# A change to a kernel

A Trainium2 kernel in raw Bass. Each change is traced through the code before it is run; then its result is given, and at the end why.

## The inputs

From the reference program:

~~~python
D_MODEL = 2048
BATCH = 1
SEQ = 256
DEPTH = 1
GRID_W = 64
D_ATTN = D_MODEL // 2
HEAD_DIM = 128
N_ATTN_HEADS = D_ATTN // HEAD_DIM
WIN_R = 8
WIN_C = 16
D_REC = D_MODEL - D_ATTN
REC_BLOCKS = 8
REC_BLOCK_W = D_REC // REC_BLOCKS
CONV_W = 4
C_RG = 8.0
D_IN_PROJ = 3 * D_ATTN + 2 * D_REC
D_FF = -(-8 * D_MODEL // (3 * 256)) * 256
D_PLE = 256
EPS = 1e-6
NEG_INF = -1e9
A_HEADS = D_MODEL // (2 * HEAD_DIM)
A_WIDTH = A_HEADS * HEAD_DIM
DILATED_PAIRS = ((128, 1), (512, 4), (2048, 16))
BLK = 128
ROPE_THETA = 500000.0
A_ROT_DIM = HEAD_DIM // 4
B_HEADS = D_MODEL // (2 * HEAD_DIM)
MLA_Q_RANK = D_MODEL // 4
MLA_KV_RANK = D_MODEL // 4
MLA_NOPE = 128
MLA_ROPE = 64
MLA_V = 128
B_WIDTH = B_HEADS * MLA_V
MIX_WIDTH = A_WIDTH + B_WIDTH
IN_SPLITS = [A_WIDTH, 2 * A_WIDTH, 3 * A_WIDTH, 3 * A_WIDTH + MLA_Q_RANK,
             3 * A_WIDTH + MLA_Q_RANK + MLA_KV_RANK]
IN_COLS = 3 * A_WIDTH + MLA_Q_RANK + MLA_KV_RANK + MLA_ROPE
PEER_HEADS = 8
PEER_N_KEYS = 128
def setup_inputs(seed=0):
    out = dict(first_inputs(seed))
    for name, value in second_inputs(seed + 1).items():
        if name != "x":
            out[name + "_2"] = value
    return out
def setup_inputs(seed=0):
    import zlib
    import numpy as np
    out = dict(_drawn_inputs(seed))
    spreads = {}
    factors = {'b_rg_a': 8.0, 'b_rg_i': 6.383, 'g_ple_pre': 3.607}
    for name, (base, spread) in spreads.items():
        noise = np.random.default_rng([zlib.crc32(name.encode()), seed]).standard_normal(out[name].shape)
        drawn = base * np.exp(spread * noise) if base else spread * noise
        out[name] = __import__('jax').numpy.asarray(drawn.astype(out[name].dtype))
    for name, factor in factors.items():
        out[name] = (out[name] * factor).astype(out[name].dtype)
    return out
~~~

## The kernel

This version passes the check below. Parts that the changes do not touch are left out, as marked.

~~~python
from contextlib import ExitStack, contextmanager
import numpy as np
import concourse.bass as bass
from concourse import mybir
ALU = mybir.AluOpType
ACT = mybir.ActivationFunctionType
AXX = mybir.AxisListType.X
F32 = mybir.dt.float32
F32R = mybir.dt.float32r
I32 = mybir.dt.int32
U32 = mybir.dt.uint32
P = 128
S = 256
T = S // P
D = 2048
KD = D // P
# ... lines 17 to 19 left out
GRID_W, ROWS = 64, S // 64
WIN_R, WIN_C = 8, 16
# ... lines 22 to 24 left out
KF = FF // P
# ... lines 26 to 28 left out
LAT = 512
# ... lines 30 to 33 left out
NEXP = NKEY * NKEY
NEB = NEXP // P
RAW = 4
PARTS = 4
WOVEN = 48
# ... lines 39 to 41 left out
BAND = 512
CH = 2048
SLOTS = 8
DOWN = KF
HID_Q = KF // 4
ADA_W = 512
ADA_G = 6 * D // ADA_W
ADA_EARLY = 1
ADA_DOWN = ADA_EARLY + KF // 4
ADA_FFN = ADA_DOWN + 7
ADA_U = ADA_FFN + 1
ADA_U_FIRST = WOVEN
ADA_U_STEPS = (ADA_G - ADA_U) * KD
DOWN_ADA = (ADA_FFN - ADA_DOWN) * KD
def down_ada(m):
    return range(max(m - 3, 0) * DOWN_ADA // (DOWN - 3), max(m - 2, 0) * DOWN_ADA // (DOWN - 3))
def down_ada_loads(m):
    def at(i):
        return max(0, 3 + -(-(2 * i - 6) * (DOWN - 3) // DOWN_ADA))
    return [i for i in range(2, DOWN_ADA // 2) if at(i) == m]
def down_ada_ends(g):
    return next(m for m in range(DOWN) if (g - ADA_DOWN + 1) * KD <= down_ada(m).stop)
ADA_SLOTS = 8
# ... lines 65 to 72 left out
N_IN = 40
# ... lines 74 to 91 left out
def build_program(nc, io):
    PLAN, N_CHUNKS = stream_plan()
    with ExitStack() as ctx:
        place = {}
        def sb(name, shape, dt=F32):
            place[name] = -(-nc.sbuf_base // 32) * 32
            return ctx.enter_context(nc.sbuf_tensor(name, shape, dt))
        def rounded(name, over, first, words):
            return nc.alloc_sbuf_tensor_at(name, [P, words], F32R, offset=place[over] + 4 * first)
        sems = {}
        def sem(name):
            if name not in sems:
                sems[name] = ctx.enter_context(nc.semaphore(name))
            return sems[name]
        ring = sb("ring", [P, SLOTS * CH])
        resid = sb("resid", [P, T, D])
        nat = sb("nat", [P, T, D])
        xT = sb("xT", [P, KD, S])
        aux = sb("aux", [P, 2, D])
        big = sb("big", [P, KF * S])
# ... lines 112 to 118 stand in the diff
        modc = sb("modc", [P, 2, KD])
        ssq = sb("ssq", [P, T, 4])
        st = sb("st", [P, 32])
        stats = sb("stats", [P, T, 4, 6])
        mv = sb("mv", [P, T, 2])
        sp = sb("sp", [P, 4, 2 * RB])
        mxs = sb("mxs", [P, 2, 2 * T])
        den = sb("den", [P, 2, 2 * T])
        cact = sb("cact", [P, KD])
        idle = sb("idle", [P, 2])
# ... lines 129 to 148 left out
        bias1 = misc[:, 0:NH * 6 * GRID_W].rearrange("p (h r c) -> p h r c", h=NH, r=6)
        rg_w = misc[:, 3072:3072 + 32 * P].rearrange("p (z g b c) -> p z g b c", z=2, g=2, b=RB)
        scratch1 = misc[:, 3072:5120]
# ... lines 152 to 157 stand in the diff
        dot_sum = misc[:, 6656:7168].rearrange("p (b s) -> p b s", b=2)
        rotT = misc[:, 4096:4096 + 9 * S].rearrange("p (h s) -> p h s", h=9)
        rope_scr = misc[:, 4096:4096 + 4 * 288]
        scratch2 = misc[:, 4096:4096 + 1536]
        scratch3 = misc[:, 0:1536]
        heads_sq = misc[:, 6656:7168].rearrange("p (b s) -> p b s", b=2)
        subk = misc[:, 6400:6656].rearrange("p (a k) -> p a k", a=2)
        qb = misc[:, 0:2 * S].rearrange("p (b s) -> p b s", b=2)
        gidx = misc[:, 512:768].bitcast(I32).rearrange("p (t k) -> p t k", t=T)
        gwt = misc[:, 768:1024].rearrange("p (t k) -> p t k", t=T)
# ... lines 168 to 186 left out
        ada_acc_u = auxf[:, 0:ADA_W]
        mod_rows_u = auxf[:, ADA_W:ADA_W + D]
        def beside(name, over, lo_over, lo_first):
            gap = (place[lo_over] - place[over]) // 4 + lo_first
            both = rounded(name, over, 0, gap + KD * S)
            hi = both[:, 0:KD * S].rearrange("p (k s) -> p k s", k=KD)
            lo = both[:, gap:gap + KD * S].rearrange("p (k s) -> p k s", k=KD)
            def pair(k):
                at = both[:, k * S:(k + 1) * S]
# ... lines 196 to 232 left out
        last_rows = [aux[:, 0, :], aux[:, 1, :], gain_row]
        result = xT[:, :, :].rearrange("p k s -> p (k s)").rearrange("p (t c) -> p t c", t=T)
        weight_dram = nc.dram_tensor("weight_dram", [P, NEB * S], F32).ap()
        ple_dram = nc.dram_tensor("ple_dram", [P, T * D], F32).ap()
        gelu_dram = nc.dram_tensor("gelu_dram", [P, NEB * S], F32).ap()
        mod_dram = nc.dram_tensor("mod_dram", [6, D], F32).ap()
        ada_loaded = [sem(f"ada_loaded{i}") for i in range(ADA_SLOTS // 2)]
        multiplied = sem("multiplied")
        taken = sem("taken")
        for n in ("x_in", "cols_in", "consts_in", "bias_in", "rg_in", "bias_masked", "dve_step", "act_step",
# ... lines 243 to 249 stand in the diff
                  "score_out", "out_ready", "out_done", "sk_in", "mixed_out", "iota_done",
                  "topk_exp_in", "topk_exp_out", "modc_ready", "softplus_in", "softplus_exp",
                  "hid_hi", "hid_ready", "chosen", "gate_summed", "dots_summed", "x_normed",
# ... lines 253 to 268 left out
        def wait_multiplied(eng, phase, j, it=0, per=0):
# ... lines 270 to 276 left out
        def ada_bank(g):
            return bank[0 if isinstance(g, int) and ADA_DOWN - 1 <= g < ADA_DOWN + 3 else 4]
        def wait_bank(pe, phase, o, it=0, per=0):
# ... lines 280 to 282 left out
        def loop(eng, n):
            return eng.Fori(0, n)
        class Steps:
# ... lines 286 to 297 left out
            def loop(self, n, per):
                with self.eng.Fori(0, n) as it:
                    start, self.off = self.n, it * per
                    yield it
                    assert self.n == start + per, (self.n - start, per)
                self.off = 0
                self.n = start + n * per
# ... lines 305 to 412 left out
        class PacedDVE:
# ... lines 414 to 418 left out
            def biased(self, h):
# ... lines 420 to 434 left out
                v.tensor_scalar(mxs[:, h % 2, T:2 * T], mxs[:, h % 2, 0:T], -1.0, None, ALU.mult).then_inc(
# ... lines 436 to 448 left out
            def low(self, h):
                v, kind, steps, g = self.v, self.kind, self.steps, self.off + h
                v.wait_ge(sem(f"{kind}_sq"), g + 1)
                if self.sums:
                    sq, total, done = self.sums
                    if h:
                        i = v.tensor_tensor(total, sq(0) if h == 1 else total, sq(h), ALU.add)
                        if h == NH - 1:
                            i.then_inc(done, 1)
                        else:
                            steps.link(i)
                v.scalar_tensor_tensor(out=self.lo[:, h, :], in0=bank[7][:, 0:S],
                                       scalar=self.gain_of(h), in1=self.hi[:, h, :].bitcast(F32), op0=ALU.mult,
                                       op1=ALU.subtract).then_inc(sem(f"{kind}_lo"), 1)
        class PacedACT:
# ... lines 464 to 476 left out
            def turned(self, h):
# ... lines 478 to 481 left out
                a.activation(self.prT.rearrange("p c q -> p (c q)"), bank[6][:, :], ACT.Copy).then_inc(
                    sem(f"{kind}_pt_out"), 1)
            def out(self, h):
# ... lines 485 to 487 left out
                a.activation(self.hi[:, h, :], ps, ACT.Copy, scale=self.gain_of(h)).then_inc(sem(f"{kind}_hi"), 1)
# ... lines 489 to 492 left out
        def split_turn_hi(a, name, n, hi, scale):
            for k in range(n):
                a.wait_ge(sem("x_turned"), TURN_AT[name] + k + 1)
                a.activation(hi[:, k, :], bank[4 + k % 4][:, 0:S], ACT.Copy, scale=scale(k)).then_inc(
# ... lines 497 to 508 left out
        def mod_lo(v, steps, name, k, hi, lo):
# ... lines 510 to 515 left out
            v.tensor_tensor(lo[:, k, :], pT[:, k % 2, :], hi[:, k, :].bitcast(F32), ALU.subtract).then_inc(
                sem("x_lo_out"), 1)
        def split_turn_lo(v, name, n, hi, lo, scale):
            for k in range(n):
                v.wait_ge(sem("x_hi_out"), TURN_AT[name] + k + 1)
                v.scalar_tensor_tensor(out=lo[:, k, :], in0=bank[4 + k % 4][:, 0:S], scalar=scale(k),
                                       in1=hi[:, k, :].bitcast(F32), op0=ALU.mult, op1=ALU.subtract).then_inc(
# ... lines 523 to 525 left out
        def _(sp_):
# ... lines 527 to 530 left out
            def ada_load(j, g, ada_to=ada_ring):
                s = 2 * j % ADA_SLOTS
                sp_.wait_ge(sem("ada_used"), KD * g + 2 * j + 2)
# ... lines 534 to 548 left out
            sp_.wait_ge(sem("ada_used"), ADA_SLOTS)
# ... lines 550 to 617 left out
            sp_.wait_ge(sem("mod_ready"), ADA_G)
# ... lines 619 to 628 left out
        def _(pe):
            pe.wait_ge(sem("pT_in"), 16)
            def pproj_panel(c):
# ... lines 632 to 634 left out
                for t in range(T):
                    for k in range(2):
                        at = (c % 2) * 2 * BAND + k * BAND
# ... lines 638 to 647 left out
            pe.wait_ge(sem("ones_set"), 1)
# ... lines 649 to 705 left out
            def wout_chunk(n, halves=range(T), between=None):
# ... lines 707 to 712 left out
                hi, lo = ((heads1_hi, heads1_lo), (rec1_hi, rec1_lo))[part]
                return moving_chunk(n, lambda t: wout_bank(2 * (i // 2) + t), of_half(hi, 4 * q),
                                    of_half(lo, 4 * q), q == 0, q == 1, halves, between)
            def mean(part):
                pe.wait_ge(sem("heads_summed"), part + 1)
                for t in range(T):
# ... lines 719 to 728 stand in the diff
            pe.wait_ge(sem("at1_lo"), NH)
            for n in range(N_IN + 1, N_IN + 13):
                if n == N_IN + 8:
                    pe.wait_ge(sem("rec_lo_out"), RB)
                wout_chunk(n).then_inc(multiplied, 1)
                if n in (N_IN + 2, N_IN + 5):
                    mean((n - N_IN) // 5)
            for n in range(N_IN + 13, N_IN + 16):
# ... lines 737 to 778 left out
            pe.wait_ge(sem("mod_ready"), ADA_DOWN - 1)
            def down_chunk(m, halves=range(T), between=None):
                half, q, c = m // (2 * HID_Q), m // 2 % HID_Q, 2 * (m // (2 * HID_Q)) + m % 2
                high_first = m == DOWN - 1 and 0 in halves
                if 0 in halves:
                    pe.wait_ge(sem("hi_ready" if high_first else "lo_ready"), SPLIT_DOWN + m + 1)
                    pe.wait_ge(sem("hid_ready"), half * HID_Q + q + 1)
                    if q == 0 and half:
                        pe.wait_ge(sem("mod_ready"), ADA_DOWN + 3)
# ... lines 788 to 802 left out
            def down_sums(m):
                if m == 2:
# ... lines 805 to 811 stand in the diff
            for m in range(DOWN - 3):
                down_chunk(m, between=lambda: down_sums(m)).then_inc(multiplied, 1)
            for m in range(DOWN - 3, DOWN):
                i = down_chunk(m, (0,))
                if m >= DOWN - 2:
                    i.then_inc(sem("down_half"), 1)
            for m in range(DOWN - 3, DOWN):
                i = down_chunk(m, (1,))
                i.then_inc(multiplied, 1)
                if m == DOWN - 3:
                    ada_sum(ADA_FFN - 1)
            pe.wait_ge(sem("mod_ready"), ADA_FFN)
# ... lines 824 to 845 left out
                                    each=(lambda k: n4_next(4 * q + k)) if c == 0 else None)
            for k in range(4):
# ... lines 848 to 856 stand in the diff
            pe.wait_ge(sem("hn_ready"), 3)
            pe.wait_ge(sem("mod_ready"), ADA_U)
# ... lines 859 to 1108 left out
            with loop(pe, WOVEN // PARTS - 1) as it:
                for j in range(PARTS):
                    dots_of_block(j + PARTS, it)
            dots_of_block(ADA_U_FIRST, 0)
            for g in range(ADA_U, ADA_G):
                first = ADA_U_FIRST + 1 + (g - ADA_U) * KD
                with loop(pe, KD // PARTS) as it:
# ... lines 1116 to 1122 stand in the diff
            pe.wait_ge(sem("mod_ready"), ADA_G)
            def values_of_block(j, it, start=False, stop=False):
                pe.wait_ge(sem("lo_ready"), SPLIT_EXP + NEB + j + 1 + PARTS * it)
                if j % 2 == 0:
                    pe.wait_ge(sem("coef_ready"), j // 2 + 1 + PARTS // 2 * it)
                for t in reversed(range(T)):
                    if start and t == 0:
                        pe.wait_ge(sem("gelu_done"), NEB)
# ... lines 1131 to 1142 left out
            for t in range(T):
                for j in range(NEB - PARTS, NEB):
                    if t == 0:
                        pe.wait_ge(sem("lo_ready"), SPLIT_EXP + NEB + j + 1)
# ... lines 1147 to 1157 left out
        def _(a):
# ... lines 1159 to 1163 left out
            a.wait_ge(sem("ones_set"), 1)
# ... lines 1165 to 1170 left out
            def copy_out(phase, o, dst, it=0, per_chunks=0, chunk=0, func=ACT.Copy, width=BAND, signal=True):
# ... lines 1172 to 1175 left out
                return i
            def upper_in(n):
                a.wait_ge(raw_loaded[n % RAW], 16 * (n // RAW + 1))
# ... lines 1179 to 1184 stand in the diff
                    .then_inc(sem("ple_copied"), 1)
            a.wait_ge(sem("x_in"), 16 * T)
            a.activation(resid[:, 1, :], nat[:, 1, :], ACT.Square, accum_out=st[:, 1:2]).then_inc(sem("x_normed"), 1)
# ... lines 1188 to 1191 left out
            a.activation(nat[:, 1, :], nat[:, 1, :], ACT.Copy, scale=st[:, 17:18]).then_inc(sem("x_normed"), 1)
# ... lines 1193 to 1195 left out
            for k in range(KD):
                a.wait_ge(sem("x_turned"), TURN_AT["n1"] + k + 1)
                a.activation(x1_hi[:, k, :], bank[4 + k % 4][:, 0:S], ACT.Copy, scale=x_gain(k)).then_inc(
# ... lines 1199 to 1285 left out
            a.wait_ge(multiplied, N_IN)
# ... lines 1287 to 1295 left out
            def heads_out(c):
                for t in range(T):
                    wait_multiplied(a, "wout", 2 * c + 1)
                    a.activation(mixed1[:, t, c * BAND:(c + 1) * BAND], wout_bank(2 * c + t)[:, :], ACT.Copy,
                                 scale=st[:, 20 + t:21 + t]).then_inc(taken, 1)
            for i in range(4, 13):
                if i == 4:
                    heads_out(0)
                if i in (4, 6, 8):
                    heads_out(i // 2 - 1)
# ... lines 1306 to 1311 stand in the diff
                             accum_out=ssq[:, t, c:c + 1]).then_inc(sem("mixed_sq"), 1)
                a.wait_ge(sem("mixed_sq"), n + 1)
# ... lines 1314 to 1325 left out
            for t in range(T):
# ... lines 1327 to 1332 left out
                a.activation(nat[:, t, 1024:2048], resid[:, t, 1024:2048], ACT.Copy, scale=st[:, 16 + t:17 + t]).then_inc(
# ... lines 1334 to 1337 left out
            def ffn_upper(j, it=0):
                a.wait_ge(raw_loaded[j % RAW], 16 * ((SPLIT_GU + j) // RAW + 1) + 32 * it)
                wait_multiplied(a, "gateup", j - PARTS, it, 8)
                a.activation(ffn_hi[j % PARTS], ffn_raw[j % RAW], ACT.Copy).then_inc(sem("hi_ready"), 1)
            def gated(it, uppers):
                for j in range(4):
# ... lines 1344 to 1347 left out
                    for c in (2 * j, 2 * j + 1):
                        if c < uppers:
# ... lines 1350 to 1355 stand in the diff
                a.activation(ffn_hi[m % PARTS], ffn_raw[m % RAW], ACT.Copy).then_inc(sem("hi_ready"), 1)
            def hidden_hi(n):
# ... lines 1358 to 1360 left out
                a.activation(hid_part(n)[:, 0], hid_raw[n % HID_Q], ACT.Copy).then_inc(sem("hid_hi"), 1)
            for j in range(1, PARTS):
                ffn_upper(j)
            with loop(a, KF // 4 - 1) as it:
                gated(it, 8)
            gated(KF // 4 - 1, 4)
            def down_out(o):
                wait_multiplied(a, "down", 2 * HID_Q * (o // 4) + 2 * HID_Q - 2 + o // 2 % 2)
                a.activation(nat[:, o % 2, o // 2 * BAND:(o // 2 + 1) * BAND], down_bank(o)[:, :], ACT.Copy)
# ... lines 1370 to 1372 left out
            for m in range(4, DOWN):
                if m % 2 == 0 and 2 <= m // 2 < 2 * HID_Q:
                    hidden_hi(m // 2)
# ... lines 1376 to 1381 stand in the diff
                a.activation(ffn_hi[j % PARTS], ffn_raw[j % RAW], ACT.Copy).then_inc(sem("hi_ready"), 1)
            def down_squares(t):
                for c in (2, 3):
                    if t == 0:
                        a.wait_ge(sem("down_half"), c - 1)
                    else:
                        wait_multiplied(a, "down", DOWN - 4 + c)
# ... lines 1389 to 1398 left out
            def n4_upper(k):
                a.wait_ge(sem("x_turned"), TURN_AT["n4"] + k + 1)
                a.activation(n4_hi[:, k, :], bank[4 + k % 4][:, 0:S], ACT.Copy, scale=n4_gain(k)).then_inc(
# ... lines 1402 to 1427 left out
            for j in range(4, 16):
                if j % 4 == 3:
                    if j == 7:
                        a.wait_ge(sem("root_taken"), 4)
                    for t in range(T):
# ... lines 1433 to 1438 stand in the diff
                             bias=st[:, 26 + t:27 + t]).then_inc(sem("hn_ready"), 1)
            def x_uppers(q):
# ... lines 1441 to 1445 left out
            a.activation(idle[:, 0:1], ones[:, 0:1], ACT.Sigmoid)
# ... lines 1447 to 1470 left out
            def lat_upper(k):
                a.wait_ge(sem("x_turned"), TURN_AT["n6"] + k + 1)
                a.activation(lat_hi[:, k, :], bank[4 + k % 4][:, 0:S], ACT.Copy, scale=lat_gain(k)).then_inc(
                    sem("x_hi_out"), 1)
            def heads_turned(chunk):
                turned, _, ta = turn_sems("tq")
                for e in range(*TURN_CHUNK[chunk]):
                    if e % 2:
                        a.wait_ge(turned, e + 1)
                        a.activation(natT[:, e - 1, :], bank[4 + e % 4][:, 0:S], ACT.Copy).then_inc(ta, 1)
# ... lines 1481 to 1484 left out
            def pair_out(i, o, half):
                for s in range(2):
                    at = (4 * (i % 2) + 2 * s) * S
                    wait_multiplied(a, "mla", i - UQR_AT)
                    a.activation(aux[:, half, at:at + 2 * S], out_bank("mla", o + s)[:, :], ACT.Copy).then_inc(taken, 1)
# ... lines 1490 to 1496 left out
            for i in range(4, P2_N - 3):
                at, s_ = (at2, i - 30) if i < 41 else (at3, i - 42)
# ... lines 1499 to 1570 left out
            def query(j, it):
# ... lines 1572 to 1574 left out
                a.activation(qb[:, j % 2, :], out_bank("pq", j)[:, 0:S], ACT.Copy).then_inc(taken, 1)
            def score_copy(j, it):
                a.wait_ge(sem("scores"), it * 8 + j + 1)
                a.activation(score[:, it * 8 + j, :], bank[4 + j % 2][:, 0:S], ACT.Copy).then_inc(sem("score_out"), 1)
# ... lines 1579 to 1587 left out
            def upper(j, it=0, first=False):
                a.wait_ge(raw_loaded[j % RAW], 16 * (SPLIT_EXP // RAW + j // RAW + 1) + 16 * it)
                if not first:
                    a.wait_ge(sem("expert_used"), j - PARTS + 1 + PARTS * it)
                a.activation(part_hi[j % PARTS], raw[j % RAW], ACT.Copy).then_inc(
                    sem("hi_ready"), 1)
            def gelu(j, it=0, first=False):
                a.wait_ge(sem("dots_summed"), j + 1 + PARTS * it)
                if j % 2 == 0 and not first:
                    a.wait_ge(gelu_stored[j // 2 % 2], 16 * (j // 4) + 16 * it)
                a.activation(gelu_out[:, j // 2 % 2, (j % 2) * S:(j % 2 + 1) * S],
                             dot_sum[:, j % 2, :], ACT.Gelu).then_inc(sem("gelu_done"), 1)
                if j % 2:
                    a.wait_ge(sem("gelu_done"), j + 1 + PARTS * it)
                    if isinstance(it, int):
                        a.dma_start(gelu_dram[:, (j - 1) * S:(j + 1) * S], gelu_out[:, j // 2 % 2, :]).then_inc(
                            gelu_stored[j // 2 % 2], 16)
                    else:
                        a.dma_start(gelu_dram[:, bass.ds(((j - 1) + PARTS * it) * S, 2 * S)],
                                    gelu_out[:, j // 2 % 2, :]).then_inc(gelu_stored[j // 2 % 2], 16)
            for j in range(WOVEN):
                upper(PARTS + j)
# ... lines 1610 to 1620 stand in the diff
                    a.wait_ge(sem("expert_used"), NEB + 2 * q - 2 + PARTS * it)
                a.activation(coef_hi[:, q % 2, :], weight_in[:, q % 2, :], ACT.Copy).then_inc(sem("coef_hi_ready"), 1)
            for j in range(PARTS):
                upper(NEB + j)
                gelu(NEB - PARTS + j)
# ... lines 1626 to 1642 left out
        def _(v):
# ... lines 1644 to 1646 left out
            def roots(count, eps, n=2, src=0, dst=16, parts=None):
                rms_n[0] += 1
                v.tensor_scalar(st[:, src:src + n], st[:, src:src + n], 1.0 / count, eps, ALU.mult, ALU.add)\
                    .then_inc(sem("rms_in"), 1)
# ... lines 1651 to 1657 stand in the diff
            lam = cols[:, COLS["lam"]:COLS["lam"] + 2 * RB]
            link(v.tensor_scalar(sp[:, 0, :], lam, -1.0, None, ALU.mult))
            v.tensor_tensor(sp[:, 0, :], sp[:, 0, :], lam, ALU.max).then_inc(sem("softplus_in"), 1)
# ... lines 1661 to 1673 left out
            v.memset(mxs[:, 0, 0:1], 0.0).then_inc(sem("root_taken"), 1)
# ... lines 1675 to 1682 left out
            def lower_in(n, part=None):
                v.wait_ge(sem("hi_ready"), n + 1)
                cs = slice(0, CH) if part is None else slice(part * CH // 2, (part + 1) * CH // 2)
                i = v.tensor_tensor(raw_lo[n % RAW][:, cs], ffn_raw[n % RAW][:, cs], ffn_hi[n % PARTS][:, cs].bitcast(F32),
                                    ALU.subtract)
                if part == 0:
                    mark(i)
                else:
                    i.then_inc(sem("lo_ready"), 1)
# ... lines 1692 to 1694 left out
            for k in range(KD):
                v.wait_ge(sem("x_hi_out"), TURN_AT["n1"] + k + 1)
                v.scalar_tensor_tensor(out=x1_lo[:, k, :], in0=bank[4 + k % 4][:, 0:S], scalar=x_gain(k),
                                       in1=x1_hi[:, k, :].bitcast(F32), op0=ALU.mult, op1=ALU.subtract).then_inc(
# ... lines 1699 to 1741 left out
            def bias_1(h, t):
                at = 2 - 2 * t
# ... lines 1744 to 1785 left out
            v.memset(mxs[:, 0, 0:1], 0.0).then_inc(sem("ada_used"), ADA_SLOTS)
            v.wait_ge(sem("ada_used"), ADA_SLOTS)
            v.memset(mxs[:, 0, 0:1], 0.0).then_inc(sem("ada_rowsum"), 1)
# ... lines 1789 to 1806 left out
            for b in range(RB):
# ... lines 1808 to 1810 left out
                v.scalar_tensor_tensor(out=rec1_lo[:, b, :], in0=recH[:, b * S:(b + 1) * S], scalar=gain("g_rec_out")(b),
                                       in1=rec1_hi[:, b, :].bitcast(F32), op0=ALU.mult, op1=ALU.subtract).then_inc(
                    sem("rec_lo_out"), 1)
            lower_in(N_IN + 6)
            v.tensor_reduce(conv_tmp[:, 1, :], rec1_sq.rearrange("p k s -> p s k"), AXX, ALU.add).then_inc(
                sem("heads_summed"), 1)
            lower_in(N_IN + 7)
            v.wait_ge(sem("cact_ready"), 1)
            def ada(k, g, ring_=ada_ring, acc=ada_acc):
# ... lines 1820 to 1835 stand in the diff
                v.tensor_tensor(mod_row[0:1, :], ada_bank(g)[0:1, 0:ADA_W], mod_row[0:1, :], ALU.add).then_inc(
                    sem("mod_ready"), 1)
            def some_ada(first):
                for k in range(first, first + 4):
                    ada(k % KD, k // KD)
            def mixed_in(n, t, c):
# ... lines 1842 to 1851 left out
                v.memset(mxs[:, 0, 0:1], 0.0).then_inc(sem("mixed_piece"), 1)
# ... lines 1853 to 1861 left out
            lower_in(N_IN + 8)
            mean_roots(1)
            v.memset(conv_tmp[:, :, :], 0.0).then_inc(sem("zeros_set"), 1)
            lower_in(N_IN + 9)
            some_ada(4)
            lower_in(N_IN + 10)
# ... lines 1868 to 1875 stand in the diff
            lower_in(N_IN + 13)
            lower_in(N_IN + 14)
            mixed_in(2, 0, 1)
            mixed_in(3, 1, 1)
            lower_in(N_IN + 15)
            for t in range(T):
# ... lines 1882 to 1896 left out
                v.memset(mxs[:, 0, 0:1], 0.0).then_inc(sem("root_taken"), 1)
# ... lines 1898 to 1937 left out
            def hidden_lo(n):
                v.wait_ge(sem("hid_hi"), n + 1)
                v.tensor_tensor(hid_part(n)[:, 1], hid_raw[n % HID_Q], hid_part(n)[:, 0].bitcast(F32),
                                ALU.subtract).then_inc(sem("hid_ready"), 1)
# ... lines 1942 to 1947 left out
            for m in range(3, DOWN):
                if m % 2 == 0 and 2 <= m // 2 < 2 * HID_Q:
                    hidden_lo(m // 2)
                if 2 * HID_Q + 6 <= m < 2 * HID_Q + 10:
# ... lines 1952 to 1954 left out
                    v.wait_ge(sem("row_in"), 16 * (T + 3))
                    mark(v.tensor_tensor(nat[:, o % 2, cs], nat[:, o % 2, cs], aux[:, 1, cs], ALU.mult))
# ... lines 1957 to 1971 stand in the diff
                v.tensor_tensor(raw_lo[j % RAW], ffn_raw[j % RAW], ffn_hi[j % PARTS].bitcast(F32), ALU.subtract)\
                    .then_inc(sem("lo_ready"), 1)
# ... lines 1974 to 1980 left out
            def down_taken(t, c):
                cs = slice(c * BAND, (c + 1) * BAND)
                v.wait_ge(sem("down_sq"), 2 * t + c - 1)
                v.tensor_tensor(nat[:, t, cs], down_bank(2 * c + t)[:, :], aux[:, 1, cs], ALU.mult).then_inc(taken, 1)
# ... lines 1985 to 1995 left out
            def n4_lower(k):
                v.wait_ge(sem("x_hi_out"), TURN_AT["n4"] + k + 1)
                v.scalar_tensor_tensor(out=n4_lo[:, k, :], in0=bank[4 + k % 4][:, 0:S], scalar=n4_gain(k),
                                       in1=n4_hi[:, k, :].bitcast(F32), op0=ALU.mult, op1=ALU.subtract).then_inc(
# ... lines 2000 to 2020 left out
            v.memset(mxs[:, 0, 0:1], 0.0).then_inc(sem("root_taken"), 1)
# ... lines 2022 to 2031 left out
            for j in range(4, 16):
# ... lines 2033 to 2039 left out
                    v.wait_ge(sem("modc_in"), 32)
                    v.tensor_scalar(modc[:, 0, :], modc[:, 0, :], 1.0, None, ALU.add).then_inc(sem("modc_ready"), 1)
# ... lines 2042 to 2048 stand in the diff
            def gated_sum(t):
                gated_piece(3, t)
# ... lines 2051 to 2059 left out
            def normed(t):
                link(v.tensor_scalar(st[:, 26 + t:27 + t], mv[:, t, 0:1], st[:, 16 + t:17 + t], -1.0, ALU.mult, ALU.mult))
                v.memset(mxs[:, 0, 0:1], 0.0).then_inc(sem("root_taken"), 1)
# ... lines 2063 to 2072 left out
            v.tensor_scalar(nat[:, 1, 0:D // 2], resid[:, 1, 0:D // 2], mv[:, 1, 0:1], st[:, 17:18],
                            ALU.subtract, ALU.mult).then_inc(sem("hn_ready"), 1)
# ... lines 2075 to 2095 left out
            def lat_norm(c):
# ... lines 2097 to 2103 left out
                for t in range(T):
                    at = lat[:, t, c * LAT:(c + 1) * LAT]
# ... lines 2106 to 2112 left out
            def lat_lower(k):
                v.wait_ge(sem("x_hi_out"), TURN_AT["n6"] + k + 1)
                v.scalar_tensor_tensor(out=lat_lo[:, k, :], in0=bank[4 + k % 4][:, 0:S], scalar=lat_gain(k),
                                       in1=lat_hi[:, k, :].bitcast(F32), op0=ALU.mult, op1=ALU.subtract).then_inc(
# ... lines 2117 to 2180 left out
            for i in range(3, P2_N - 3):
                at, s_ = (at2, i - 30) if i < 41 else (at3, i - 42)
# ... lines 2183 to 2187 left out
                if i == 11:
                    v.wait_ge(taken, out_no("qk2", 0))
                    v.wait_ge(sem("mod_out"), 16 * ADA_U)
# ... lines 2191 to 2197 left out
                if i in (11, 18, 22, 26):
                    v.memset(mxs[:, 0, 0:1], 0.0).then_inc(sem("rope_done"), 1)
                if i in TURN_CHUNK:
                    heads_turned(i)
                if i in (35, 36):
# ... lines 2203 to 2205 left out
                    if i == 36:
                        v.memset(mxs[:, 0, 0:1], 0.0).then_inc(sem("rotq_ready"), 1)
# ... lines 2208 to 2245 left out
            def scales2(t, then):
                one_root(t, 1.0, EPS_LN, mv[:, t, 1:2], then)
                link(v.tensor_scalar(st[:, 26 + t:27 + t], mv[:, t, 0:1], st[:, 16 + t:17 + t], -1.0, ALU.mult, ALU.mult))
                v.memset(mxs[:, 0, 0:1], 0.0).then_inc(sem("root_taken"), 1)
# ... lines 2250 to 2262 left out
            v.memset(mxs[:, 0, 0:1], 0.0).then_inc(sem("root_taken"), 1)
# ... lines 2264 to 2267 left out
            v.tensor_scalar(nat[:, 1, 0:D // 2], resid[:, 1, 0:D // 2], mv[:, 1, 0:1], st[:, 17:18],
                            ALU.subtract, ALU.mult).then_inc(sem("h2_ready"), 1)
            lower_in(SPLIT_PQ)
            v.wait_ge(sem("root_taken"), 8)
            v.memset(mxs[:, 0, 0:1], 0.0).then_inc(sem("score_out"), 2)
# ... lines 2273 to 2291 left out
            def lower(j, it=0):
                v.wait_ge(sem("hi_ready"), SPLIT_EXP + j + 1 + PARTS * it)
                v.tensor_tensor(part_lo[j % PARTS], raw[j % RAW],
                                part_hi[j % PARTS].bitcast(F32), ALU.subtract).then_inc(sem("lo_ready"), 1)
# ... lines 2296 to 2307 left out
            def shifted():
                val4 = tk_val.rearrange("p t h k -> p (t h) k")
                v.tensor_tensor(tk_abf[:, 0].rearrange("p t h k -> p (t h) k"), val4,
                                val4[:, :, 0:1].to_broadcast([P, T * 2, 16]), ALU.subtract).then_inc(
# ... lines 2312 to 2316 left out
            def hot(t, a_):
                at = tk_ab[:, a_, t * 32:(t + 1) * 32]
# ... lines 2319 to 2338 left out
            def all_chosen():
                v.memset(mxs[:, 0, 0:1], 0.0).then_inc(sem("chosen"), 1)
# ... lines 2341 to 2426 left out
            def coefficients_lo(q, it=0):
                v.wait_ge(sem("coef_hi_ready"), q + 1 + PARTS // 2 * it)
                v.tensor_tensor(coef_lo[:, q % 2, :], weight_in[:, q % 2, :], coef_hi[:, q % 2, :].bitcast(F32),
                                ALU.subtract).then_inc(sem("coef_ready"), 1)
# ... lines 2431 to 2441 stand in the diff
                    g = ADA_U + i // KD - 1
                    at = (g - ADA_U) * ADA_W
                    v.wait_ge(sem("ada_rowsum"), g + 2)
                    v.tensor_tensor(mod_rows_u[0:1, at:at + ADA_W], ada_bank(g)[0:1, 0:ADA_W],
# ... lines 2446 to 2453 stand in the diff
                    coefficients(q + 1, it)
                    coefficients_lo(q + 1, it)
                    lower(NEB + PARTS + 2 * q, it)
                    lower(NEB + PARTS + 2 * q + 1, it)
            coefficients(NEB // 2 - 1)
            coefficients_lo(NEB // 2 - 1)
# ... lines 2460 to 2474 left out
        def _(g_):
# ... lines 2476 to 2493 left out
            for half in range(2):
                q = slice(GRID_W * half, GRID_W * (half + 1))
                rest = GRID_W - WIN_C
                lo = bias1[q, :, :, WIN_C:GRID_W].rearrange("p h r c -> p (h r) c")
                hi = bias1[q, :, :, 0:rest].rearrange("p h r c -> p (h r) c")
# ... lines 2499 to 2507 left out
            g_.wait_ge(multiplied, N_IN)
            for t in range(T):
                g_.dma_start(resid[:, t, :], io["x"][0, t * P:(t + 1) * P, :]).then_inc(sem("row_in"), 16)
            g_.wait_ge(multiplied, N_IN + 8)
            row_in(aux[:, 0, :], "g_mix_post", sem("row_in"))
            def mod_piece(g):
                at = bass.ds(g * ADA_W, ADA_W) if not isinstance(g, int) else slice(g * ADA_W, (g + 1) * ADA_W)
                flat = mod_dram.rearrange("(o m) d -> o (m d)", o=1)
                if not isinstance(g, int):
                    g_.wait_ge(sem("mod_out"), 16 * g)
                    g_.nop(nofuse=True)
                g_.dma_start(mod_row[0:1, :], io["b_ada"][:, at]).then_inc(sem("mod_b_in"), 16)
                g_.wait_ge(sem("mod_ready"), g + 1)
                g_.nop(nofuse=True)
                g_.dma_start(flat[:, at], mod_row[0:1, :]).then_inc(sem("mod_out"), 16)
# ... lines 2523 to 2525 left out
            row_in(aux[:, 1, :], "g_ffn_post", sem("row_in"))
            row_in(aux[:, 0, :], "g_ple_post", sem("row_in"))
# ... lines 2528 to 2531 left out
            g_.wait_ge(sem("mod_out"), 16 * ADA_FFN)
# ... lines 2533 to 2537 left out
            g_.wait_ge(sem("mod_out"), 16 * ADA_U)
# ... lines 2539 to 2586 left out
            g_.wait_ge(sem("mod_ready"), ADA_G)
            def load_pair(q, it=0):
                at = slice(2 * q * S, (2 * q + 2) * S) if isinstance(it, int) else \
                    bass.ds((2 * q + PARTS * it) * S, 2 * S)
                g_.dma_start(weight_in[:, q % 2, :], weight_dram[:, at]).then_inc(pair_loaded[q % 2], 16)
                g_.dma_start(gelu_in[:, q % 2, :], gelu_dram[:, at]).then_inc(pair_loaded[q % 2], 16)
# ... lines 2593 to 2595 left out
            for b in range(2):
                g_.wait_ge(gelu_stored[b], 16 * NEB // 4)
            g_.wait_ge(sem("expert_used"), NEB)
            g_.wait_ge(sem("mod_u_out"), 16)
            done = 0
            for n, (name, m) in enumerate(((None, G2), ("ln2_g", 0), ("ln2_b", 0), (None, None))):
                rounds = NEB // PARTS // 4 if n < 3 else NEB // PARTS - 1 - done
                with loop(g_, rounds) as it:
                    for q in range(2):
                        g_.wait_ge(sem("coef_ready"), q + 1 + PARTS // 2 * done + PARTS // 2 * it)
# ... lines 2606 to 2683 left out
~~~

## The check

Each version is built for the chip and then run in the instruction-level simulator with its race detector on. The run must end, and the outputs must be finite and agree with the reference within bounds. A version can fail by a data race, a semaphore race, a deadlock, NaN or inf, wrong values, a read of memory that it has not written, or a refusal by the build. The simulator fills memory that was never written with NaN and refuses most reads of bytes that still belong to an earlier tile.

## Change 1, to the kernel above

~~~diff
--- before.py
+++ after.py
@@ -112,7 +112,9 @@
         misc = sb("misc", [P, 7168])
         cols = sb("cols", [P, NCOLS])
         ident = sb("ident", [P, P])
-        ones = sb("ones", [P, P])
+        sb("ones", [P, P])
+        ones_r = rounded("ones_r", "ones", 0, P)[:, :]
+        ones = ones_r.bitcast(F32)
         rope_t = sb("rope_t", [P, T, 2 * (ROT_A + ROT_B)])
         pT = sb("pT", [P, 2, S])
         conv_tmp = sb("conv_tmp", [P, 2, S])
@@ -152,6 +154,8 @@
         ada_ring = misc[:, 0:ADA_SLOTS * ADA_W].rearrange("p (s c) -> p s c", s=ADA_SLOTS)
         ada_acc = misc[:, 4096:4096 + ADA_W]
         mod_row = misc[:, 5120:5120 + ADA_W]
+        ada_hi, ada_lo = (rounded(n, "misc", at, ADA_W)[:, :] for n, at in (("ada_hi", 4608), ("ada_lo", 5632)))
+        ada_hi_u, ada_lo_u = (rounded(n, "aux", at, ADA_W)[:, :] for n, at in (("ada_hi_u", 2560), ("ada_lo_u", 3072)))
         ada_ring_u = misc[:, 2048:2048 + ADA_SLOTS * ADA_W].rearrange("p (s c) -> p s c", s=ADA_SLOTS)
         silu_g = misc[:, 6144:6656].rearrange("p (b s) -> p b s", b=2)
         up_sum = misc[:, 6656:7168].rearrange("p (b s) -> p b s", b=2)
@@ -243,7 +247,7 @@
                   "pool_step", "ones_set", "rms_in", "root_out", "hn_ready", "xr_padded",
                   "conv_done", "gates", "gates_taken", "gates_ready", "rec_b2", "rec_root",
                   "rec_scan", "rec_sum", "rec_sq", "row_in", "ssq_in", "resid_piece", "silu_done",
-                  "ada_used", "ada_sum", "ada_rowsum", "mod_ready", "mod_b_in", "mod_out",
+                  "ada_used", "ada_rounded", "ada_sum", "ada_rowsum", "mod_ready", "mod_b_in", "mod_out",
                   "cact_ready", "modc_in", "misc_in", "lat_ready", "rope_done", "rotq_ready",
                   "rows_in", "h2_ready", "scores", "staged", "zeros_set", "hi_ready", "lo_ready",
                   "expert_used", "gelu_done", "coef_raw", "coef_hi_ready", "coef_ready",
@@ -719,10 +723,10 @@
                     m = pe.matmul(bank[5][:, 2 * part + t:2 * part + t + 1], conv_tmp[:, part, t * P:(t + 1) * P],
                                   ones[:, 0:1], start=True, stop=True)
                 m.then_inc(sem("means"), 1)
-            def ada_sum(g, acc=ada_acc):
+            def ada_sum(g, hi=ada_hi, lo=ada_lo):
                 pe.wait_ge(sem("ada_sum"), g + 1)
-                m = pe.matmul(ada_bank(g)[0:1, 0:ADA_W], ones[:, 0:1], acc, start=True, stop=True)
-                m.then_inc(sem("ada_rowsum"), 1)
+                pe.matmul(ada_bank(g)[:, 0:ADA_W], ones_r, hi, start=True, stop=False)
+                pe.matmul(ada_bank(g)[:, 0:ADA_W], ones_r, lo, start=False, stop=True).then_inc(sem("ada_rowsum"), 1)
             pe.wait_ge(sem("at1_lo"), 4)
             pe.wait_ge(taken, out_no("wout", 0))
             wout_chunk(N_IN, between=lambda: at1.values(NH - 1)).then_inc(multiplied, 1)
@@ -805,7 +809,7 @@
                     pe.wait_ge(taken, out_no("down", 0))
                     ada_sum(ADA_DOWN - 1)
                 for g in range(ADA_DOWN, ADA_FFN - 1):
-                    if m == down_ada_ends(g) - 1:
+                    if m == down_ada_ends(g):
                         if g >= ADA_DOWN + 3:
                             pe.wait_ge(taken, out_no("down", 4))
                         ada_sum(g)
@@ -848,9 +852,10 @@
                 n4_turn(k)
             for j in range(13):
                 pgate_chunk(j).then_inc(multiplied, 1)
-            ada_sum(ADA_FFN)
             for j in range(13, 16):
                 m = pgate_chunk(j, (0,))
+                if j == 13:
+                    ada_sum(ADA_FFN)
             m.then_inc(sem("pgate_half"), 1)
             for j in range(13, 16):
                 pgate_chunk(j, (1,)).then_inc(multiplied, 1)
@@ -1116,7 +1121,7 @@
                     for j in range(PARTS):
                         dots_of_block(first + j, it)
                 dots_of_block(first + KD, 0) if g == ADA_G - 1 else None
-                ada_sum(g, ada_acc_u)
+                ada_sum(g, ada_hi_u, ada_lo_u)
             for j in range(ADA_U_FIRST + ADA_U_STEPS + 2, NEB):
                 dots_of_block(j, 0)
             pe.wait_ge(sem("score_out"), 2 + 16)
@@ -1179,6 +1184,10 @@
                 if n >= PARTS:
                     a.wait_ge(multiplied, n - PARTS + 1)
                 a.activation(ffn_hi[n % PARTS], ffn_raw[n % RAW], ACT.Copy).then_inc(sem("hi_ready"), 1)
+            def ada_upper(g, acc=ada_acc, hi=ada_hi):
+                a.wait_ge(sem("ada_used"), ADA_SLOTS + KD * g + KD)
+                a.wait_ge(sem("ada_rowsum"), g + 1)
+                a.activation(hi, acc, ACT.Copy).then_inc(sem("ada_rounded"), 1)
             def ple_out(o):
                 a.wait_ge(sem("pproj_done"), o // 2 + 1)
                 a.activation(pproj_out[:, o % 2, o // 2 * BAND:(o // 2 + 1) * BAND], bank[o % 4][:, :], ACT.Copy)\
@@ -1306,6 +1315,8 @@
                 if i == 6:
                     root(6, 10)
                 upper_in(N_IN + 3 + i)
+                if i == 11:
+                    ada_upper(0)
             def mixed_squares(n, t, c):
                 a.wait_ge(sem("mixed_piece"), n + 1)
                 a.activation(bank[5][:, :], mixed1[:, t, c * BAND:(c + 1) * BAND], ACT.Square,
@@ -1350,6 +1361,7 @@
                             ffn_upper(PARTS + c, it)
                         else:
                             down_upper(c - uppers)
+                ada_upper(ADA_EARLY + it)
             def down_upper(m):
                 a.wait_ge(raw_loaded[m % RAW], 16 * ((SPLIT_DOWN + m) // RAW + 1))
                 wait_multiplied(a, "down", m - PARTS)
@@ -1376,6 +1388,9 @@
                 if 2 * HID_Q + 2 <= m < 2 * HID_Q + 6:
                     down_out(m - 2 * HID_Q - 2)
                 down_upper(m)
+                for g in range(ADA_DOWN, ADA_FFN):
+                    if m == down_ada_ends(g):
+                        ada_upper(g)
             def pgate_upper(j):
                 a.wait_ge(raw_loaded[j % RAW], 16 * ((SPLIT_PG + j) // RAW + 1))
                 wait_multiplied(a, "pgate", j - PARTS)
@@ -1433,6 +1448,8 @@
                         gate_out(j // 4 - 1, t)
                 if j > 4:
                     pgate_upper(j)
+                if j == 13:
+                    ada_upper(ADA_FFN)
             def n5_half(t, first, last):
                 a.wait_ge(sem("root_taken"), 5 + t)
                 a.activation(nat[:, t, first:last], resid[:, t, first:last], ACT.Identity, scale=st[:, 16 + t:17 + t],
@@ -1610,11 +1627,16 @@
                 gelu(j, first=j < PARTS)
                 if j in EXP_AT:
                     choice_exp(EXP_AT[j])
-            done = WOVEN // PARTS - 1
-            with loop(a, NEB // PARTS - 2 - done) as it:
+            for g in range(ADA_U, ADA_G):
+                with loop(a, KD // PARTS) as it:
+                    for j in range(PARTS):
+                        upper(WOVEN + (g - ADA_U) * KD + PARTS + j, it)
+                        gelu(WOVEN + (g - ADA_U) * KD + j, it)
+                ada_upper(g, ada_acc_u, ada_hi_u)
+            with loop(a, (NEB - WOVEN - ADA_U_STEPS) // PARTS - 1) as it:
                 for j in range(PARTS):
-                    upper((2 + done) * PARTS + j, it)
-                    gelu((1 + done) * PARTS + j, it)
+                    upper(WOVEN + ADA_U_STEPS + PARTS + j, it)
+                    gelu(WOVEN + ADA_U_STEPS + j, it)
             def coefficients_hi(q, it=0, first=False):
                 a.wait_ge(sem("coef_raw"), q + 1 + PARTS // 2 * it)
                 if not first:
@@ -1651,7 +1673,7 @@
                 v.wait_ge(sem("root_out"), rms_n[0])
                 got = st[:, 2:4] if n == 2 else st[:, 8:12]
                 link(v.reciprocal(st[:, dst:dst + n], got))
-            v.memset(ones[:, :], 1.0).then_inc(sem("ones_set"), 1)
+            v.memset(ones_r, 1.0).then_inc(sem("ones_set"), 1)
             mark(v.memset(xrT[:, :, 0:2], 0.0))
             v.memset(xrT[:, :, 2 + S:XP], 0.0).then_inc(sem("xr_padded"), 1)
             v.wait_ge(sem("cols_in"), 16)
@@ -1820,16 +1842,18 @@
                 s = k % ADA_SLOTS
                 v.wait_ge(ada_loaded[s // 2], 16 * (KD // ADA_SLOTS) * g + 16 * (k // ADA_SLOTS + 1))
                 if k == 0:
-                    v.wait_ge(sem("ada_rowsum"), g + 1)
+                    if not isinstance(g, int) or g:
+                        v.wait_ge(sem("ada_sum"), g)
                     i = v.tensor_scalar(acc, ring_[:, s, :], cact[:, k:k + 1], None, ALU.mult)
                 else:
                     v.wait_ge(sem("ada_used"), ADA_SLOTS + KD * g + k)
                     i = v.scalar_tensor_tensor(out=acc, in0=ring_[:, s, :], scalar=cact[:, k:k + 1],
                                                in1=acc, op0=ALU.mult, op1=ALU.add)
                 i.then_inc(sem("ada_used"), 1)
-            def ada_end(g):
-                v.wait_ge(sem("ada_used"), ADA_SLOTS + KD * g + KD)
-                v.memset(mxs[:, 0, 1:2], 0.0).then_inc(sem("ada_sum"), 1)
+            def ada_end(g, acc=ada_acc, hi=ada_hi, lo=ada_lo):
+                v.wait_ge(sem("ada_rounded"), g + 1)
+                v.wait_ge(sem("ada_rowsum"), g + 1)
+                v.tensor_tensor(lo, acc, hi.bitcast(F32), ALU.subtract).then_inc(sem("ada_sum"), 1)
             def ada_row(g):
                 v.wait_ge(sem("ada_rowsum"), g + 2)
                 v.wait_ge(sem("mod_b_in"), 16 * g + 16)
@@ -1868,8 +1892,8 @@
             some_ada(8)
             lower_in(N_IN + 11)
             some_ada(12)
+            lower_in(N_IN + 12)
             ada_end(0)
-            lower_in(N_IN + 12)
             v.wait_ge(sem("row_in"), 16 * (T + 1))
             mixed_in(0, 0, 0)
             mixed_in(1, 1, 0)
@@ -1957,15 +1981,20 @@
                 if m == 3:
                     ada_row(ADA_DOWN - 1)
                 for g in range(ADA_DOWN, ADA_FFN):
-                    if m == down_ada_ends(g) + 2:
+                    if m == down_ada_ends(g) + 3:
                         ada_row(g)
+                ended = [g for g in range(ADA_DOWN, ADA_FFN) if m == down_ada_ends(g)]
                 for i in down_ada(m):
-                    ada(i % KD, ADA_DOWN + i // KD)
-                    if i % KD == KD - 1:
-                        ada_end(ADA_DOWN + i // KD)
+                    if not ended or ADA_DOWN + i // KD == ended[0]:
+                        ada(i % KD, ADA_DOWN + i // KD)
                 down_lower(m)
+                for g in ended:
+                    ada_end(g)
+                    for i in down_ada(m):
+                        if ADA_DOWN + i // KD > g:
+                            ada(i % KD, ADA_DOWN + i // KD)
             for g in range(ADA_DOWN, ADA_FFN - 1):
-                if down_ada_ends(g) + 2 >= DOWN:
+                if down_ada_ends(g) + 3 >= DOWN:
                     ada_row(g)
             def pgate_lower(j):
                 v.wait_ge(sem("hi_ready"), SPLIT_PG + j + 1)
@@ -2042,7 +2071,7 @@
                 if 5 <= j < 13:
                     ada(2 * (j - 5), ADA_FFN)
                     ada(2 * (j - 5) + 1, ADA_FFN)
-                if j == 12:
+                if j == 13:
                     ada_end(ADA_FFN)
             ada_row(ADA_FFN)
             lower_in(SPLIT_P2)
@@ -2431,11 +2460,13 @@
             for j in range(WOVEN, NEB):
                 if j == NEB - 2:
                     coefficients_lo(0)
+                i = j - ADA_U_FIRST
                 lower(j + PARTS - 1)
+                if i in range(KD, ADA_U_STEPS + 1, KD):
+                    ada_end(ADA_U + i // KD - 1, ada_acc_u, ada_hi_u, ada_lo_u)
                 dots_summed(j)
                 if j == NEB - 3:
                     coefficients(0)
-                i = j - ADA_U_FIRST
                 if i == 0:
                     v.wait_ge(sem("mod_u_in"), 16)
                 if i in (KD + 2, 2 * KD + 2, 3 * KD + 2, 4 * KD + 2):
@@ -2446,8 +2477,6 @@
                                     mod_rows_u[0:1, at:at + ADA_W], ALU.add).then_inc(sem("mod_ready"), 1)
                 if 0 <= i < ADA_U_STEPS:
                     ada(i % KD, ADA_U + i // KD, ada_ring_u, ada_acc_u)
-                    if i % KD == KD - 1:
-                        ada_end(ADA_U + i // KD)
             lower(NEB + PARTS - 1)
             with loop(v, NEB // PARTS - 1) as it:
                 for q in range(2):
~~~

### Trace

1. Hunks in order.
 - `ones` becomes an F32R allocation (`ones_r`) with an F32 bitcast view.
 - New `ada_hi` is misc 4608–5119, `ada_lo` misc 5632–6143, `ada_hi_u` aux 2560–3071, `ada_lo_u` aux 3072–3583.
 - New semaphore `ada_rounded`.
 - PE `ada_sum` becomes two F32R matmuls into all 128 partitions of `ada_bank(g)`.
 - PE sums in the down phase move from `down_ada_ends(g) - 1` to `down_ada_ends(g)`. The `ADA_FFN` sum moves after the first half of chunk 13.
 - ACT gains `ada_upper` at i == 11, at the end of `gated`, at `down_ada_ends`, at j == 13 and once per expert group. Its expert loop is split.
 - `ones` is memset through `ones_r`.
 - DVE `ada` waits `ada_sum` instead of `ada_rowsum`. `ada_end` becomes a subtraction. `ada_end(0)`, the down-phase ends and rows, the `ADA_FFN` end and the expert ends move later.

2. Constants: FF = 5632, KF = DOWN = 44, HID_Q = 11, ADA_G = 24, ADA_DOWN = 12, ADA_FFN = 19, ADA_U = 20, ADA_U_STEPS = 64, DOWN_ADA = 112.

3. Do the new buffers overlap live ones? Misc holds ring 0–4095, acc 4096–4607, hi 4608–5119, mod_row 5120–5631, lo 5632–6143, silu_g from 6144: disjoint. In aux, acc_u 0–511, rows 512–2559, hi_u to 3071, lo_u to 3583, of 4096 words. `rotT` covers hi and lo later, but DVE waits `mod_out` at `16 * ADA_U` at i == 11, which follows row 19 and so sum 19. Some views (lines 168 to 186) are left out, so only the printed ones are checked.

4. Operand legality. ACT writes `hi` as F32R and DVE writes `lo` as F32R from F32 inputs, the forms already used for `ffn_hi` and `raw_lo`. Both matmul operands are F32R, 128 by 128 and 128 by 512. The output is 512 fp32, one bank, which the Trainium skill's PSUM page allows. Whether the builder takes a VectorE `memset` on F32R is something the Trainium skill does not say; 1.0 is exact under rounding. This stays a small open risk.

5. Accumulation: `start=True, stop=False`, then `start=False, stop=True`, adjacent on PE. The first clears the bits of the bank over four quadrants and the second adds. Nothing falls between them. Every row of the bank receives the column sum, and `ada_row` reads `[0:1, 0:ADA_W]`: value hi + lo, finer than a single rounded operand.

6. Handshake for one g. `ada_used` starts at 8, and step k of g brings it to 8 + 16g + k + 1. `ada_upper` waits 8 + 16g + 16, so acc is complete. It also waits `ada_rowsum` g + 1: one initial increment plus sums 0..g−1, so hi is free. `ada_end` waits `ada_rounded` g + 1 and the same row sum, so lo is free and acc is complete through ACT's wait. `ada(0, g+1)` waits `ada_sum` g + 1, so both readers of acc have finished. PE waits `ada_sum` g + 1, which covers hi through DVE's wait on ACT. The single increment sits on the second matmul; the skill's TensorE page states that matmuls complete in program order, so hi is released correctly too.

7. For g = 0, the removed row-sum wait at k == 0 was met by DVE's own memset and guarded no other engine. ACT at i == 11 runs `upper_in(N_IN + 14)`, needing `multiplied` N_IN + 11. That needs lower parts through N_IN + 10, issued by DVE before `some_ada(12)`. DVE then does lower N_IN + 11, `some_ada(12)`, lower N_IN + 12, and `ada_end(0)` waits on ACT. No edge returns to `ada_end(0)`.

8. Gate-up, g = 1..11. ACT's `ada_upper(ADA_EARLY + it)` follows all eight uppers, the last needing PE's chunk 7 of this trip. Could DVE sit in `ada_end` before a lower or gating step ACT needs? The DVE body (lines 1898 to 1937) is left out and the diff leaves it alone. The printed tail fits an end at the trip's close: `ada_sum(ADA_DOWN - 1)` is at down m == 2 and its row at m == 3. No printed line makes a cycle; this is the largest unseen dependency.

9. Down phase. `stop` = (m−2)·112//41 reaches 16n at m = 8, 14, 20, 26, 32, 38, 43 for g = 12..18. At m = 8, `down_ada(8)` is 13..15, so g = 12 ends; then `down_lower(8)`, then `ada_end(12)`. At m = 14 the range is 30..31; at m = 20 it is 46..48, so item 48 (k = 0 of g = 15) is deferred until after `ada_end(14)`, which its `ada_sum` wait needs. ACT does `down_upper(m)` before `ada_upper(g)`, and DVE's adds for g precede `down_lower(m)`. Neither waits on the other's later work.

10. Is a row lost or a bank reused early? Rows fall at m = 11, 17, 23, 29, 35, 41, each before the next end. That order keeps the next sum behind DVE's read. g = 18 would give 46, and its row was already outside this loop: the tail loop excludes it, and PE's later wait on `mod_ready` ADA_FFN needs it (its line is left out).

11. PE chunk 22 waits `mod_ready` 15, the row of g = 14, now at DVE m = 23. Does DVE reach it? `down_lower(22)` needs upper 22, which needs chunk 18 multiplied; sum 14 is in chunk 20. `hidden_lo(11)` preceded the row before as well, since its test stands first at m = 22. DVE at m = 23 does not need chunk 22, so the wait is met.

12. g = 15: PE chunk 26 waits `taken` for `out_no("down", 4)`, supplied by `down_out(0..3)` on ACT at m = 24..27. ACT at m = 26 passes `ada_upper(15)` after DVE's adds, and `down_out(3)` waits on chunk 21. `down_upper(26)` needs chunk 22. Chunk 26 is not required.

13. Do SP's loads close a cycle with the deferred adds? `at(i)` picks m with `down_ada(m).start` ≥ 2i−6, so a load at m needs only DVE trips below m; those need raw chunks up to m−1. SP's order is left out; with loads by rising m it closes. The last end, g = 18 at m = 43, needs upper 43 and thus chunk 39; PE's first halves of 41..43 need parts made before that end.

14. `ADA_FFN`: adds finish at DVE j = 12, ACT's upper is at j = 13 after needing chunk 9, and DVE's end is at j = 13. PE runs chunk 13's first half and then sums into bank 4. `mod_ready` ADA_U guards what follows. Chunk 12 was already open around the old position, so no additional pgate accumulator becomes live in bank 4 if all four chunks of the panel share theirs.

15. ACT expert split: uppers 52..67, 68..83, 84..99, 100..115; gelus 48..111; then 3 trips give uppers 116..127 and gelus 112..123. The tail gives 124..127. Bases are multiples of 4, so slots and counts agree.

16. Expert ends, first trip: DVE i = 15 (j = 63) completes g = 20. ACT runs upper 67, gelu 63 and `ada_upper(20)`. At i = 16 DVE does lower 67, `ada_end(20)`, `dots_summed(64)`, then `ada(0, 21)`. PE sums after block 64, and the row is at i = 18, before i = 32. Last: i = 64 (j = 112), `ada_end(23)`, PE sums after block 113, row at i = 66. `i` is now set before its first use. PE need not pass sum g to let `ada_end(g)` start, only sum g−1.

17. Weighing: the riskiest access is ACT's overwrite of `ada_hi` while PE may read it, closed by `a.wait_ge(sem("ada_rowsum"), g + 1)`. The open risks are the unseen gate-up placement of `ada_end` and the F32R memset. No printed line yields a fault, so the forecast is that the version should pass.

Verdict before the run: it passes the check (chance of passing: 77 in 100).

### Result

The version was refused by the build.

~~~text
AssertionError: memset: ap has dtype dt.float32r, which MEMSET cannot write (the compiler back end fails NEFF generation with NCC_IXCG864, an ISA check); memset a float32 bitcast of the access pattern instead, ap.bitcast(dt.float32), which fills it with the constant's float32 bits (a float32r matmul truncates the low 12 mantissa bits of whatever the tile holds)
  line 2710, in kernel: build_program(nc, io)
  line 1664, in build_program: @block.vector
  line 1676, in _: v.memset(ones_r, 1.0).then_inc(sem("ones_set"), 1)
~~~

## Trying a fix

The message refuses a `memset` whose access pattern has dtype float32r, which MEMSET cannot write, and places it at `v.memset(ones_r, 1.0)`. Step 4 named that question and left it open. Change 1 allocates `ones_r` through `rounded`, whose tensor is F32R, and replaced `v.memset(ones[:, :], 1.0)` by a write through that F32R view. The build stops there, before any instruction runs. A repair that keeps the memset has to write the same bytes through an F32 access pattern while PE still reads `ones_r` as F32R. `ones` is already `ones_r.bitcast(F32)`, so the fill needs no second buffer or copy. The constant 1.0 has zero low mantissa bits, so the truncation which the message describes loses nothing. The other printed memsets go to F32 tiles; `ada_hi` and `ada_lo` are written by `activation` and `tensor_tensor`.

~~~diff
--- before.py
+++ after.py
@@ -1674,5 +1674,5 @@
                 got = st[:, 2:4] if n == 2 else st[:, 8:12]
                 link(v.reciprocal(st[:, dst:dst + n], got))
-            v.memset(ones_r, 1.0).then_inc(sem("ones_set"), 1)
+            v.memset(ones, 1.0).then_inc(sem("ones_set"), 1)
             mark(v.memset(xrT[:, :, 0:2], 0.0))
             v.memset(xrT[:, :, 2 + S:XP], 0.0).then_inc(sem("xr_padded"), 1)
~~~

The fill now has dtype F32 and covers the same 128 by 128 words, so the refusal goes. `ones_set` still follows the write and guards PE and ACT as before, and no count or space changes. The matmuls read exact ones. What remains is a second fault that the build hid: the left-out gate-up placement of `ada_end`, or a left-out user of the new ranges or of the other partitions of `ada_bank`. The printed handshakes close, so a pass is likelier. Chance of passing: 80 in 100.

The patched version passed the check.

The run confirms the cause: with the memset through `ones` the version builds and passes, though the patched version was not run on a chip. The patch cures the fault for the check and gives up no part of the change. "The other printed memsets go to F32 tiles" rests, for `xrT`, on a left-out line. The pass shows that no other memset was refused, so no other place needs mending.

## Why change 1 failed

The rule comes from the builder's message: a memset may not write a float32r access pattern, and it has to go through a float32 bitcast of the same bytes. The builder asserts this while it traces the Vector block. Before the change, `ones` was `sb("ones", [P, P])` with the default `F32`, and that kept the same memset legal.

On a chip. The build refuses this version, so no program exists and nothing reaches a chip.

The trace in hindsight. Step 4 went wrong. It reached the right question, whether the builder takes a VectorE `memset` on F32R, and then filed it as "a small open risk" without resolving it. Step 17 then forecast a pass on "No printed line yields a fault", which is false: `v.memset(ones_r, 1.0)` is printed in the diff and is the line refused. The forms that step 4 did clear, an ACT activation and a DVE subtraction writing F32R, say nothing about a memset.

The printed code gave a warning. The change itself makes an F32 view, `ones = ones_r.bitcast(F32)`, yet the memset was moved to `ones_r`. The writes that step 4 cleared compute from an input, and no memset printed in the earlier kernel names an F32R destination. That does not prove a refusal, but it made the memset the one new form of F32R write in the change, and step 17 should have ranked it above the slot reuse of `ada_hi`.

The handshake and loop counts of steps 6 to 16 are not contradicted by the result, and the patched version, which keeps those lines, passed.

To carry over. When a buffer is retyped to float32r, check the destination dtype of each instruction that writes it, one opcode at a time. A memset has to go through the float32 bitcast even where activations and `tensor_tensor` write float32r.
